# A change to a kernel

A Trainium2 kernel in raw Bass. Each change is traced through the code before it is run; then its result is given, and at the end why.

## The inputs

From the reference program:

~~~python
D_MODEL = 1024
BATCH = 1
SEQ = 512
DEPTH = 1
DEC_BATCH = 8
DEC_SEQ = 8
PAST_LEN = 2048
PAGE_SIZE = 128
A_GROUPS = ((128, 1), (512, 4), (2048, 16))
A_N_GROUPS = 3
A_HEADS = 8
A_HEAD_DIM = 64
A_WIDTH = A_HEADS * A_HEAD_DIM
A_STEPS = 128
A_BLOCK = 128
B_CHUNK = 128
B_GROUPS = 8
B_WIDTH = D_MODEL
B_GROUP_DIM = B_WIDTH // B_GROUPS
MOE_GROUPS = 4
MOE_EXPERTS_PER_GROUP = 4
MOE_EXPERTS = MOE_GROUPS * MOE_EXPERTS_PER_GROUP
MOE_TOP_K = 2
MOE_HIDDEN = 512
EPS = 1e-6
IN_COLS = 3 * A_N_GROUPS * A_WIDTH + 2 * B_WIDTH + 2 * D_MODEL
kernel_name = 'hybrid_dilated_attn_sgu_hmoe_step'
_drawn_inputs = setup_inputs
def setup_inputs(seed: int = 0) -> dict:
    key = jax.random.key(seed)
    ks = iter(jax.random.split(key, 40))
    def nrm(shape, scale):
        return jax.random.normal(next(ks), shape, jnp.float32) * scale
    L, D = DEPTH, D_MODEL
    x_prompt = nrm((BATCH, SEQ, D), 1.0)
    x_sample = nrm((DEC_BATCH, DEC_SEQ, D), 1.0)
    cache_kv_w128 = nrm((L, DEC_BATCH, min(A_GROUPS[0][0], PAST_LEN), 2, A_HEADS, A_HEAD_DIM), 1.0)
    cache_kv_w512 = nrm((L, DEC_BATCH, min(A_GROUPS[1][0], PAST_LEN), 2, A_HEADS, A_HEAD_DIM), 1.0)
    cache_kv_w2048 = nrm((L, DEC_BATCH, min(A_GROUPS[2][0], PAST_LEN), 2, A_HEADS, A_HEAD_DIM), 1.0)
    c_prompt = nrm((BATCH, D), 1.0)
    c_sample = nrm((DEC_BATCH, D), 1.0)
    return {
        'x_prompt': x_prompt,
        'x_sample': x_sample,
        'cache_kv_w128': cache_kv_w128,
        'cache_kv_w512': cache_kv_w512,
        'cache_kv_w2048': cache_kv_w2048,
        'c_prompt': c_prompt,
        'c_sample': c_sample,
        'w_ada': nrm((L, D, 6 * D), 0.5 * D ** -0.5),
        'b_ada': nrm((L, 6 * D), 0.02),
        'norm1_g': 1.0 + nrm((L, D), 0.05),
        'norm2_g': 1.0 + nrm((L, D), 0.05),
        'w_in': nrm((L, D, IN_COLS), D ** -0.5),
        'sgu_ln_g': 1.0 + nrm((L, B_WIDTH), 0.05),
        'sgu_ln_b': nrm((L, B_WIDTH), 0.02),
        'sgu_w': jnp.tril(nrm((L, B_GROUPS, B_CHUNK, B_CHUNK), B_CHUNK ** -0.5)),
        'sgu_b': 1.0 + nrm((L, B_GROUPS, B_CHUNK), 0.1),
        'w_pa': nrm((L, A_WIDTH, D), A_WIDTH ** -0.5),
        'w_pb': nrm((L, B_WIDTH, D), B_WIDTH ** -0.5),
        'w_o': nrm((L, D, D), D ** -0.5),
        'w_route_group': nrm((L, D, MOE_GROUPS), D ** -0.5),
        'b_route_group': nrm((L, MOE_GROUPS), 0.01),
        'w_route_expert': nrm((L, MOE_GROUPS, D, MOE_EXPERTS_PER_GROUP), D ** -0.5),
        'b_route_expert': nrm((L, MOE_GROUPS, MOE_EXPERTS_PER_GROUP), 0.01),
        'w_gate': nrm((L, MOE_EXPERTS, D, MOE_HIDDEN), D ** -0.5),
        'w_up': nrm((L, MOE_EXPERTS, D, MOE_HIDDEN), D ** -0.5),
        'w_down': nrm((L, MOE_EXPERTS, MOE_HIDDEN, D), MOE_HIDDEN ** -0.5),
        'normf_g': 1.0 + nrm((D,), 0.05),
        'w_ada_final': nrm((D, 2 * D), 0.5 * D ** -0.5),
        'b_ada_final': nrm((2 * D,), 0.02),
    }
def setup_inputs(seed=0):
    import zlib
    import numpy as np
    out = dict(_drawn_inputs(seed))
    spreads = {}
    factors = {'cache_kv_w128': 5.943,
     'cache_kv_w512': 2.905,
     'norm2_g': 3.394,
     'sgu_ln_b': 2.753,
     'sgu_b': 4.274,
     'b_route_group': 8.0,
     'b_route_expert': 8.0,
     'cache_kv_w2048': 4.329}
    for name, (base, spread) in spreads.items():
        noise = np.random.default_rng([zlib.crc32(name.encode()), seed]).standard_normal(out[name].shape)
        drawn = base * np.exp(spread * noise) if base else spread * noise
        out[name] = __import__('jax').numpy.asarray(drawn.astype(out[name].dtype))
    for name, factor in factors.items():
        out[name] = (out[name] * factor).astype(out[name].dtype)
    return out
~~~

## The kernel

This version passes the check below. Parts that the changes do not touch are left out, as marked.

~~~python
from contextlib import ExitStack
import numpy as np
import concourse.bass as bass
from concourse import mybir
F32 = mybir.dt.float32
F32R = mybir.dt.float32r
U32 = mybir.dt.uint32
ALU = mybir.AluOpType
ACT = mybir.ActivationFunctionType
AX = mybir.AxisListType
P = 128
D = 1024
KD = D // P
SEQ, NB, NT = 512, 8, 8
NS = NB * NT
TILES = 5
ROWS = [P] * 4 + [NS]
TOK = SEQ + NS
H, DH = 8, 64
AW = H * DH
# ... lines 21 to 23 left out
CH = 512
E_ALL, FF = 16, 512
CAP = 128
EROWS = 640
EPS = 1e-6
NEG = -1e30
SLOTS = 4
SLOT = 4096
# ... lines 32 to 35 left out
KEYS = STEPS + NT
KT_SLOTS = 10
QUADS = ((0, 1), (1, 5), (5, 9), (9, 13))
WORK = 14936
OW = AW + 16
def head_of(hp):
    return 2 * (hp % 4) + hp // 4
CST = {}
# ... lines 44 to 50 stand in the diff
    return at
CONST_W = const_layout()
def slopes():
    n = 24
    return np.exp2(-8.0 * np.arange(1, n + 1, dtype=np.float32) / np.float32(n)).reshape(3, 8).astype(np.float32)
def constants():
    c = np.zeros((P, CONST_W), np.float32)
    def put(name, rows, a):
        c[:rows, CST[name][0]:CST[name][1]] = a
# ... lines 60 to 70 left out
    sel = np.zeros((4, 32, P + NS))
    sel[:, 0, :P] = 1
    sel[:, 1 + r // NT, P + r] = 1
# ... lines 74 to 80 stand in the diff
def empty_slots():
    row = np.arange(E_ALL * EROWS + CAP, dtype=np.uint32)
    return np.stack([0 * row + TOK, 0 * row + 2 * TOK], axis=1).astype(np.uint32)
# ... lines 84 to 137 left out
        self.users, self.first = [], {}
    def stage(self, name, uses, user):
        self.first[name] = len(self.users)
        self.users += [user] * uses
    def bank(self, m):
        return self.banks[m % len(self.banks)]
    def wait_empty(self, pe, m):
        if m >= len(self.banks):
            self.wait_emptied(pe, m - len(self.banks))
    def wait_emptied(self, eng, m):
        user = self.users[m]
        eng.wait_ge(self.emptied[user], self.users[:m + 1].count(user))
    def wait_filled(self, eng, m):
        eng.wait_ge(self.filled, m + 1)
    def done(self, m):
        return self.emptied[self.users[m]]
def build(nc, t, out):
    ctx = ExitStack()
    with ctx:
        def sem(name):
            return ctx.enter_context(nc.semaphore(name))
# ... lines 159 to 161 left out
        HT0 = ring_w
        MIX0 = HT0 + 2 * KD * TOK
        WK0 = MIX0 + TILES * D
        KEPT0 = WK0 + WORK
        STAT0 = KEPT0 + 768 * 2 + 1536 + 2304
        base = -(-nc.sbuf_base // 32) * 32
        arena = ctx.enter_context(nc.sbuf_tensor("arena", [P, STAT0 + 672], F32))
        cst = ctx.enter_context(nc.sbuf_tensor("cst", [P, CONST_W], F32))
        kept, stat = arena[:, KEPT0:STAT0], arena[:, STAT0:STAT0 + 672]
        psum = ctx.enter_context(nc.psum_tensor("psum", [P, 8, CH], F32))
        def c_(name, rows=P):
            a, b = CST[name]
            return cst[0:rows, a:b]
# ... lines 175 to 182 left out
        def at(start, *shape):
            return shaped(arena[:, start:start + int(np.prod(shape))], shape)
# ... lines 185 to 203 left out
        mod = at(WK0, 3, 2, D)
# ... lines 205 to 236 left out
        sga = at(WK0 + 7168, TILES, D)
        x1 = sga
        mixT, mixT_lo = hT, hT_lo
# ... lines 240 to 247 stand in the diff
        gp, w1, w2 = (stat[:, 540 + 5 * n:545 + 5 * n] for n in range(3))
        rounds_f = stat[:, 560:561]
        rounds_u = stat[:, 561:562].bitcast(U32)
        tok_u = stat[:, 600:620].bitcast(U32).rearrange("p (k i a) -> p k i a", k=2, i=TILES)
        row_u = stat[:, 570:580].bitcast(U32).rearrange("p (k i) -> p k i", k=2)
        slot_u = stat[:, 580:584].bitcast(U32).rearrange("p (b n) -> p b n", b=2)
        dest_u = stat[:, 584:588].bitcast(U32).rearrange("p (b n) -> p b n", b=2)
        RT0 = KEPT0 + 6 * CH + D
        def rt(start, *shape):
            return at(RT0 + start, *shape)
        lg, eg = rt(0, TILES, 20), rt(100, TILES, 4)
        eq4, cand4, on_g, on_1, on_2 = (rt(120 + 20 * n, TILES, 4) for n in range(5))
        esel, esel2 = rt(220, TILES, 4), rt(240, TILES, 4)
        sc5, id5, e1m, e2m = (rt(260 + 5 * n, TILES) for n in range(4))
# ... lines 262 to 267 stand in the diff
        yb = at(TAIL0 + 2 * D, 2, D)
        acT, acT_lo = parts(TAIL0 + 4 * D, TAIL0 + 4 * D + CH, 4, P)
        sg, ac = at(TAIL0 + 5 * D, CH), at(TAIL0 + 5 * D + CH, CH)
# ... lines 271 to 277 left out
        ss, rs, lnr = stat[:, 152:157], stat[:, 160:165], stat[:, 168:173]
# ... lines 279 to 285 left out
        mm_filled, mm_act, mm_dve = sem("mm_filled"), sem("mm_act"), sem("mm_dve")
        tp_filled, tp_act, tp_dve = sem("tp_filled"), sem("tp_act"), sem("tp_dve")
# ... lines 288 to 291 left out
        row_out, mod_in = sem("row_out"), sem("mod_in")
# ... lines 293 to 307 left out
        def pair(name):
            return [sem(f"{name}{n}") for n in range(2)]
        half_in = [sem(f"half_in{n}") for n in range(MOE_SLOTS)]
        idx_in, xg_in, dest_in, y_out = pair("idx_in"), pair("xg_in"), pair("dest_in"), pair("y_out")
        x_filled, x_hi, x_lo, gate_read, gate_filled, sg_done, up_read, up_filled, ac_done = (sem(n) for n in (
            "x_filled", "x_hi", "x_lo", "gate_read", "gate_filled", "sg_done", "up_read", "up_filled", "ac_done"))
        at_filled, at_hi, at_lo, y0_filled, y1_filled, y0_out, y1_out, e_hi, e_lo = (sem(n) for n in (
            "at_filled", "at_hi", "at_lo", "y0_filled", "y1_filled", "y0_out", "y1_out", "e_hi", "e_lo"))
        sq3, var3, sqrt3, y_done, y_final = (sem(n) for n in ("sq3", "var3", "sqrt3", "y_done", "y_final"))
        yg_in = pair("yg_in")
        x2_done = sem("x2_done")
        pool_turn = sem("pool_turn")
        x1_in, x1_done, h2_done, rt_in, rt_exp_in, rt_exp, mask_done, rows_done, zero_out, tok_out = (
            sem(n) for n in ("x1_in", "x1_done", "h2_done", "rt_in", "rt_exp_in", "rt_exp", "mask_done", "rows_done",
                             "zero_out", "tok_out"))
# ... lines 323 to 329 stand in the diff
        mm = Ring([psum[:, b, :] for b in range(5)], mm_filled, mm_act, mm_dve)
        ada_bank = psum[:, 5, :]
        tp = Ring([psum[:, b, :] for b in (6, 7)], tp_filled, tp_act, tp_dve)
# ... lines 333 to 362 left out
        for b in range(NB + 2):
# ... lines 364 to 374 left out
            if 1 <= b <= NB:
                mm.stage(f"so{b - 1}", 1, "dve")
            if 1 <= b <= 4:
# ... lines 378 to 386 stand in the diff
        mixd = dram("mixd", (TOK, D))
        h2d = dram("h2d", (TOK, D))
        yd = dram("yd", (2 * TOK + CAP, D))
# ... lines 390 to 401 left out
        def put(name, last, *srcs):
            S0.setdefault(name, []).extend(range(len(stream), len(stream) + len(srcs)))
            stream.extend(srcs)
            slot_last.extend(last)
            split.extend([False] * len(srcs))
        def put_chunks(name, last, w, js, between=None):
# ... lines 408 to 415 left out
        def tile_by_tile(name):
            last = projected(name, 2)
# ... lines 418 to 449 left out
        put_chunks("wo", tile_by_tile("wo"), t["w_o"][0], range(2))
# ... lines 451 to 470 left out
        def wait_slot_read(eng, n):
            last = slot_last[n]
# ... lines 473 to 483 left out
        def store_rows(eng, G):
            eng.wait_ge(ada_out, G + 1)
            for j in range(4):
                r, at_ = 4 * (G - 1) + j, 32 * j
                cols = slice((r % 6) * CH, (r % 6 + 1) * CH)
# ... lines 489 to 492 left out
        def _(sp):
            for n, src in enumerate(stream):
# ... lines 495 to 498 left out
                else:
                    for part_, a in src if isinstance(src, list) else [(slice(0, src.shape[1]), src)]:
                        dst = slot(n).rearrange("p (k n) -> p k n", n=a.shape[-1])[:, part_, :]
                        sp.dma_start(dst, a).then_inc(slot_in[n % SLOTS], 16)
# ... lines 503 to 505 left out
            def load(w, e, at_, h):
                src = w[bass.ds(e, 1)] if at_ < 4 else w[bass.ds(e, 1), :, h * CH:(h + 1) * CH]
# ... lines 508 to 520 stand in the diff
                    load(w, e, at_, h)
            GATE_READ, UP_READ, DOWN_READ = (gate_read, gate_filled), (up_read, up_filled), (y0_filled, y1_filled)
            rounds = rounds_of(sp)
# ... lines 524 to 535 left out
        def _(pool):
# ... lines 537 to 556 left out
            def load_modulation(norm):
                pool.wait_ge(row_out, 32 * (8, 12)[norm])
                for v, which in enumerate((2, 0, 1)):
                    cols = slice(v * D, (v + 1) * D)
                    pool.dma_start(mod[:, which, 0, :], modp[norm:norm + 1, cols].partition_broadcast(P)).then_inc(mod_in, 16)
                    pool.dma_start(mod[0:NS, which, 1, :], mods[norm, :, cols]).then_inc(mod_in, 16)
# ... lines 563 to 618 left out
            for b in range(NB):
                if b >= 2:
                    pool.wait_ge(mm_filled, mm.first[f"so{b - 2}"] + 1)
                for g in range(3):
                    pool.dma_start(vnew[NT * g:NT * (g + 1), b % 2, :], vs[b * NT:(b + 1) * NT, g, :]
# ... lines 624 to 635 stand in the diff
            load_modulation(0)
            mm.wait_emptied(pool, mm.first["pa"] + 9)
            pool.dma_start(x1[:, 0:4, :], t["x_prompt"][0].rearrange("(i p) d -> p i d", p=P)).then_inc(x1_in, 16)
            pool.dma_start(x1[0:NS, 4, :], t["x_sample"].rearrange("b t d -> (b t) d")).then_inc(x1_in, 16)
            for i in range(TILES):
                pool.wait_ge(h2_done, i + 1)
                pool.dma_start(h2d[i * P:i * P + ROWS[i], :], hrow[0:ROWS[i], i, :]).then_inc(h2_out, 16)
# ... lines 643 to 667 stand in the diff
            def scatter(row, after, par):
                pool.dma_start(dest_u[:, par, :], slots_d[bass.ds(row, CAP), :]).then_inc(dest_in[par], 16)
# ... lines 670 to 672 left out
                pool.wait_ge(y_out[1 - par], after * 16 if par == 0 else after * 16 + 16)
                waited()
# ... lines 675 to 685 stand in the diff
                    fetch(it + 1, par, it * 4 + 2 * par + 2)
                    scatter(((it % PAIRS) * 2 + par) * EROWS + (it // PAIRS) * CAP, it + 1, par)
            for par in range(2):
                scatter((E_ALL - 2 + par) * EROWS + (rounds - 1) * CAP, rounds * PAIRS, par)
            for par in range(2):
                pool.wait_ge(y_out[par], rounds * (PAIRS * 16) + 16)
# ... lines 692 to 708 left out
        def _(pe):
# ... lines 710 to 712 left out
            def transposes(first, u, n, pieces):
                tp.wait_empty(pe, first + u)
                bank = tp.bank(first + u)
                for k, a in enumerate(pieces):
                    ins = nc.tensor.transpose(bank[0:a.shape[-1], k * n:k * n + a.shape[0]], a,
                                              c_("ident", a.shape[0])[:, 0:a.shape[0]])
                ins.then_inc(tp_filled, 1)
# ... lines 720 to 738 left out
            def project(name, lhs, j, g=0, ada_from=None):
                for half in range(2):
                    for i in range(TILES):
                        half_product(name, lhs, j, g, half, i)
                    if ada_from is not None:
                        ada_step(g + 1, ada_from + half)
            def half_product(name, lhs, j, g, half, i):
                n = S0[name][2 * j + half]
                half_wait(n)
                _, w_hi, w_lo = half_slot(n)
                m = mm.first[name] + TILES * j + i
                if half == 0:
                    mm.wait_empty(pe, m)
                for k in range(4):
                    hi, lo = ((x[:, 4 * half + k, SEQ:TOK] if i == 4 else perm(x[:, 4 * half + k, :], g, i))
                              for x in lhs)
                    three_passes(mm.bank(m)[0:ROWS[i], :], hi, lo, w_hi[:, k, :], w_lo[:, k, :],
                                 half == 0 and k == 0, half == 1 and k == 3)
                if half == 1:
                    tally(mm_filled)
# ... lines 759 to 777 left out
                        nc.tensor.matmul(mm.bank(m)[0:w, :], c_("selmod")[r, s * P:s * P + w], rows[r, :],
                                         start=True, stop=True).then_inc(mm_filled, 1)
# ... lines 780 to 796 left out
            nc.tensor.matmul(tp.bank(m)[0:NS, 0:NS], c_("rep", NT), sguT[0:NT, :, 0:NT], start=True, stop=True)
            nc.tensor.matmul(tp.bank(m)[0:NS, NS:NS + H], c_("rep", NT), sgubT[0:NT, :],
                             start=True, stop=True).then_inc(tp_filled, 1)
# ... lines 800 to 888 left out
                    nc.tensor.transpose(bank[:, g * P:(g + 1) * P], ssc[:, b % 2, g, 0:P], c_("ident"))
                pe.wait_ge(pn_ready, b + 1)
                nc.tensor.transpose(bank[0:3 * NT, 3 * P:4 * P], pnew, c_("ident")).then_inc(tp_filled, 1)
# ... lines 892 to 960 left out
                    transposes(tp.first[f"o{b - 1}"], 0, P, [oin[:, b - 1, k * P:(k + 1) * P] for k in range(4)])
            project("ga1", H_PARTS, 0)
# ... lines 963 to 969 stand in the diff
                    for j in range(4):
# ... lines 971 to 1005 stand in the diff
            ident = c_("ident")
            mm.wait_emptied(pe, len(mm.users) - 1)
            tp.wait_emptied(pe, len(tp.users) - 1)
            def turn_tokens(par, n, it, c):
                if c == 0:
                    pe.wait_ge(xg_in[par], it * 16 + 16)
# ... lines 1012 to 1065 left out
        def _(act):
            steps = [0]
            def own(ins):
                steps[0] += 1
                ins.then_inc(act_step, 1)
                act.wait_ge(act_step, steps[0])
# ... lines 1072 to 1087 left out
            def turn_in(first, u, n, dst):
                m = first + u
                empty(tp, m, dst, P, ACT.Copy, src=tp.bank(m)[:, 0:4 * n].rearrange("p (k n) -> p k n", k=4))
# ... lines 1091 to 1188 left out
            for b in range(NB + 2):
# ... lines 1190 to 1201 left out
                if b < NB:
                    act.wait_ge(s_max, b + 1)
                    for g in range(3):
                        nc.scalar.activation(ssc[:, b % 2, g, :], ssc[:, b % 2, g, :], ACT.Exp,
                                             bias=snm[:, b % 2, g:g + 1],
                                             accum_out=sden[:, b % 2, g:g + 1])
# ... lines 1208 to 1213 left out
                if b == 1:
                    act.wait_ge(row_out, 32 * 12)
# ... lines 1216 to 1220 left out
            for i in range(TILES):
                for half in range(2):
# ... lines 1223 to 1243 stand in the diff
            nc.scalar.activation(w2, w2, ACT.Exp).then_inc(rt_exp, 1)
            rounds = rounds_of(act)
            def high(at_, loads):
                raw, hi, _ = expert_half(at_)
                act.wait_ge(half_in[at_], loads)
                nc.scalar.activation(hi, raw, ACT.Copy).then_inc(e_hi, 1)
            def tokens_high(par, n, c):
                act.wait_ge(x_filled, n * 2 + c + 1)
# ... lines 1252 to 1287 left out
            last = rounds * E_ALL
# ... lines 1289 to 1308 left out
        def _(dve):
            steps = [0]
            def own(ins):
                steps[0] += 1
                ins.then_inc(dve_step, 1)
                dve.wait_ge(dve_step, steps[0])
# ... lines 1315 to 1524 left out
            for b in range(NB + 1):
# ... lines 1526 to 1567 left out
                if b >= 1:
# ... lines 1569 to 1572 left out
                        tp.wait_filled(dve, tp.first[f"ot{c - 1}"])
                    V.tensor_tensor(om, mm.bank(m), c_("dmask"), ALU.mult).then_inc(mm_dve, 1)
                if b == 0:
# ... lines 1576 to 1583 stand in the diff
                    s_, x = sga[0:n, i, c * CH:(c + 1) * CH], mix[0:n, i, c * CH:(c + 1) * CH]
                    mm.wait_filled(dve, m)
                    mm.wait_emptied(dve, mm.first[f"ga{c}"] + i)
                    own(V.tensor_tensor(s_, mm.bank(m)[0:n, :], s_, ALU.mult))
                    V.tensor_tensor(x, x, s_, ALU.add).then_inc(mm_dve, 1)
            def scale_gain(norm):
                dve.wait_ge(gain_in, 16 * (norm + 2))
                dve.wait_ge(mod_in, 16 * 6 * (norm + 1))
                for s in range(2):
                    w = (P, NS)[s]
# ... lines 1594 to 1614 stand in the diff
                    x = x1[0:n, i, j * CH:(j + 1) * CH]
                    mm.wait_filled(dve, m)
                    V.tensor_tensor(gt_tmp[0:n, :], mm.bank(m)[0:n, :], mod[0:n, 2, s, j * CH:(j + 1) * CH],
                                    ALU.mult).then_inc(mm_dve, 1)
                    mm.wait_emptied(dve, m)
                    ins = V.tensor_tensor(x, x, gt_tmp[0:n, :], ALU.add)
                    if j == 1:
                        ins.then_inc(x1_done, 1)
# ... lines 1623 to 1645 stand in the diff
                return a.unsqueeze(2).to_broadcast([P, TILES, 4])
            def first_best(values, best, onehot):
                own(V.tensor_reduce(best, values, AX.X, ALU.max))
# ... lines 1649 to 1681 stand in the diff
            own(V.tensor_scalar(sc5, c_("iota")[:, 0:TILES], float(CAP), rounds_f, ALU.mult, ALU.is_lt))
# ... lines 1683 to 1688 stand in the diff
            V.tensor_copy(row_u, rowf).then_inc(rows_done, 1)
            rounds = rounds_of(dve)
            def low(at_, made):
                raw, hi, lo = expert_half(at_)
                dve.wait_ge(e_hi, made)
                V.tensor_tensor(lo, raw, hi, ALU.subtract).then_inc(e_lo, 1)
            def tokens_low(par, n, c):
                dve.wait_ge(x_hi, n * 2 + c + 1)
                V.tensor_tensor(xgT_lo[:, par, 4 * c:4 * c + 4, :], psum[:, c, :].rearrange("p (k n) -> p k n", k=4),
                                xgT[:, par, 4 * c:4 * c + 4, :], ALU.subtract).then_inc(x_lo, 1)
            def hidden_low(done):
                dve.wait_ge(at_hi, done)
                V.tensor_tensor(acT_lo, psum[:, 4, :].rearrange("p (k n) -> p k n", k=4), acT,
                                ALU.subtract).then_inc(at_lo, 1)
            def gated(done):
                dve.wait_ge(up_filled, done + 1)
# ... lines 1705 to 1714 stand in the diff
                low(0, n * 6 + 11)
                low(1, n * 6 + 12)
# ... lines 1717 to 1726 left out
            last = rounds * E_ALL
# ... lines 1728 to 1785 left out
~~~

## The check

Each version is built for the chip and then run in the instruction-level simulator with its race detector on. The run must end, and the outputs must be finite and agree with the reference within bounds. A version can fail by a data race, a semaphore race, a deadlock, NaN or inf, wrong values, a read of memory that it has not written, or a refusal by the build. The simulator fills memory that was never written with NaN and refuses most reads of bytes that still belong to an earlier tile.

## Change 1, to the kernel above

~~~diff
--- before.py
+++ after.py
@@ -44,7 +44,7 @@
 def const_layout():
     at = 0
     for name, width in (("ident", P), ("tril", P), ("before", P), ("ones", P), ("dmask", AW), ("seltok", NT),
-                        ("selmod", P + NS), ("rep", NS), ("iota", 16), ("ebase", 16),
+                        ("selmod", P + NS), ("rep", NS), ("iota", P), ("ebase", 16),
                         ("blkt", NS), ("valid", TILES)):
         CST[name] = (at, at + width)
         at += width
@@ -74,7 +74,7 @@
     put("selmod", P, sel.reshape(P, P + NS))
     put("rep", NT, np.arange(NT)[:, None] == (r % NT)[None, :])
     put("blkt", NS, (r // NT)[:, None] == (r // NT)[None, :])
-    put("iota", P, np.arange(16)[None, :])
+    put("iota", P, np.arange(P)[None, :])
     put("ebase", P, np.arange(16)[None, :] * EROWS)
     put("valid", P, (i[:, None] + P * np.arange(TILES)[None, :]) < TOK)
     return c
@@ -240,8 +240,13 @@
         gt_tmp = at(WK0 + 14336, CH)
         hrow = at(MIX0, TILES, D)
         junk = at(KEPT0 + 6 * CH, D)
-        h2T = at(HT0, KD, TOK)
-        wrt = stat[:, 340:500].rearrange("p (k n) -> p k n", k=KD)
+        zT, zT_s = at(3 * SLOT, KD, SEQ), at(KEPT0 + 1992, KD, NS)
+        shift9, shiftT = kept[0:9, 0:D], kept[:, 1024:1096].rearrange("p (k n) -> p k n", k=KD)
+        shift_lg9, shift_lg = kept[0:9, 1100:1120], kept[:, 1120:1160].rearrange("p (s n) -> p s n", s=2)
+        wrt = kept[:, 1160:1416].rearrange("p (k n) -> p k n", k=KD)
+        lgT, fold = kept[:, 1416:1416 + TOK], kept[:, 2504:2524]
+        hot = [kept[:, a:a + TILES * P].rearrange("p (i n) -> p i n", i=TILES) for a in (0, 3072)]
+        ssa, ssb, vara = stat[:, 176:181], stat[:, 181:186], stat[:, 186:191]
         brt = stat[:, 312:332]
         snm, sden, sf = (stat[:, 512 + 6 * n:518 + 6 * n].rearrange("p (b g) -> p b g", b=2) for n in range(3))
         smin = stat[:, 530:532]
@@ -262,6 +267,8 @@
         pick, m1, m2, mask, place = (rt(280 + 80 * n, TILES, 16) for n in range(5))
         rowf = rt(680, 2, TILES)
         tmp5 = rt(690, TILES, 4, 4)
+        earlier, nth = rt(780, TILES + 1, 16), rt(880, TILES, 16)
+        tok_left, slot_f = rt(960, TILES), rt(970, 2)
         MOE_SLOTS = 6
         TAIL0 = MOE_SLOTS * SLOT
         xg = at(TAIL0, 2, D)
@@ -323,7 +330,10 @@
         hn_scaled, vn_scaled = sem("hn_scaled"), sem("vn_scaled")
         y1_scaled = sem("y1_scaled")
         sq2, var2, sqrt2 = sem("sq2"), sem("var2"), sem("sqrt2")
-        h2_out, xg_zero = sem("h2_out"), sem("xg_zero")
+        h2_out, wrt_zero, shift_in = sem("h2_out"), sem("wrt_zero"), sem("shift_in")
+        z_done, sqa = pair("z_done"), sem("sqa")
+        lgT_filled, lgT_out, before_done = sem("lgT_filled"), sem("lgT_out"), sem("before_done")
+        hot_done, hot_filled, slot_ready = sem("hot_done"), sem("hot_filled"), sem("slot_ready")
         kv_out, abias_in, scored, exped, oin_in, lse_dif, lse_exp, oc_done = (
             sem(n) for n in ("kv_out", "abias_in", "scored", "exped",
                              "oin_in", "lse_dif", "lse_exp", "oc_done"))
@@ -378,9 +388,11 @@
                 tp.stage(f"o{b - 1}", 1, "act")
         mm.stage("ga1", TILES, "act")
         mm.stage("pa", 2 * TILES, "dve")
+        tp.stage("shift", 3, "dve")
         tp.stage("mix", 2 * TILES, "dve")
         mm.stage("wo", 2 * TILES, "dve")
-        tp.stage("h2", 2 * TILES, "act")
+        Z_ORDER = [z for i in range(TILES + 2) for z in ([(i, 0)] if i < TILES else []) + ([(i - 2, 1)] if i >= 2 else [])]
+        tp.stage("z", 2 * TILES, "act")
         mm.stage("rt", TILES, "dve")
         tp.stage("pos", 1, "dve")
         modp, mods = dram("modp", (2, 3 * D)), dram("mods", (2, NS, 3 * D))
@@ -508,13 +520,15 @@
                 src = src.rearrange("a (k p) n -> p (a k) n", p=P)
                 src = src[:, 4 * h:4 * h + 4, :] if at_ < 4 else src
                 sp.dma_start(expert_half(at_ + h)[0], src).then_inc(half_in[at_ + h], 16)
-            for at_ in range(4):
+            for at_ in range(3):
                 last = max(n for n in range(N_SLOTS) if n % SLOTS == at_)
                 wait_slot_read(sp, last)
                 load(t[("w_gate", "w_up")[at_ // 2]][0], 0, at_ - at_ % 2, at_ % 2)
-            sp.wait_ge(mm_filled, mm.first["rt"] + TILES)
+            sp.wait_ge(mm_filled, mm.first["wo"] + 2 * TILES)
             for h in range(2):
                 load(t["w_down"][0], 0, 4, h)
+            sp.wait_ge(lgT_filled, TILES)
+            load(t["w_up"][0], 0, 2, 1)
             def next_pair(w, at_, read, n, e):
                 for h in range(2):
                     sp.wait_ge(read[h], n)
@@ -624,12 +638,17 @@
                                    ).then_inc(vnew_in[b % 2], 16)
             pool.wait_ge(mm_filled, mm.first[f"ss{NB - 1}"] + 1)
             pool.dma_start(gain, t["norm2_g"].partition_broadcast(P)).then_inc(gain_in, 16)
+            pool.memset(wrt, 0.0).then_inc(wrt_zero, 1)
+            pool.wait_ge(wrt_zero, 1)
             pool.dma_start(wrt[:, :, 0:4], t["w_route_group"][0].rearrange("(k p) n -> p k n", p=P)).then_inc(rt_in, 16)
             for g in range(4):
                 pool.dma_start(wrt[:, :, 4 + 4 * g:8 + 4 * g],
                                t["w_route_expert"][0, g].rearrange("(k p) n -> p k n", p=P)).then_inc(rt_in, 16)
             pool.dma_start(brt[:, 0:4], t["b_route_group"].partition_broadcast(P)).then_inc(rt_in, 16)
             pool.dma_start(brt[:, 4:20], t["b_route_expert"].rearrange("a g e -> a (g e)").partition_broadcast(P)).then_inc(rt_in, 16)
+            pool.wait_ge(row_out, 32 * 8)
+            pool.dma_start(shift9[0:1, :], modp[0:1, D:2 * D]).then_inc(shift_in, 16)
+            pool.dma_start(shift9[1:9, :], mods[0].rearrange("(b t) n -> b t n", t=NT)[:, 0, D:2 * D]).then_inc(shift_in, 16)
             tp.wait_filled(pool, tp.first[f"ot{NB - 1}"])
             pool.dma_start(mix[:, 0:4, :], mixd[0:SEQ].rearrange("(i p) n -> p i n", p=P)).then_inc(mix_back, 16)
             pool.dma_start(mix[0:NS, 4, :], mixd[SEQ:TOK]).then_inc(mix_back, 16)
@@ -643,25 +662,28 @@
             pool.wait_ge(gain_used, 1)
             pool.dma_start(gain, t["normf_g"].rearrange("(a n) -> a n", a=1).partition_broadcast(P)).then_inc(gain_in, 16)
             pool.wait_ge(h2_out, 16 * TILES)
-            mm.wait_emptied(pool, mm.first["rt"] + TILES - 1)
-            pool.memset(xg, 0.0).then_inc(xg_zero, 1)
+            for par in range(2):
+                pool.wait_ge(slot_ready, par + 1)
+                pool.indirect_dma_start(xg[:, par, :], None, h2d, bass.IndirectOffsetOnAxis(
+                    ap=slot_u[:, par, 0:1], axis=0), bounds_check=TOK - 1, oob_is_err=False).then_inc(xg_in[par], 16)
             pool.wait_ge(rows_done, 1)
             for k in range(2):
                 for i in range(TILES):
                     n = ROWS[i]
                     pool.indirect_dma_start(slots_d, bass.IndirectOffsetOnAxis(ap=row_u[0:n, k, i:i + 1], axis=0),
                                             tok_u[0:n, k, i, :], None).then_inc(tok_out, 16)
+            for par in range(2):
+                pool.dma_start(yd[2 * TOK + par:2 * TOK + par + 1, :], h2d[par:par + 1, :]).then_inc(y_out[par], 16)
+            load_modulation(1)
             pool.wait_ge(tok_out, 16 * 2 * TILES)
-            pool.wait_ge(xg_zero, 1)
             rounds = rounds_of(pool)
             def waited():
                 pool.sem_inc(pool_turn, 1)
             def fetch(it, par, turned):
                 row = ((it % PAIRS) * 2 + par) * EROWS + (it // PAIRS) * CAP
                 pool.dma_start(slot_u[:, par, :], slots_d[bass.ds(row, CAP), :]).then_inc(idx_in[par], 16)
-                pool.wait_ge(idx_in[par], it * 16 + 16)
-                if turned is not None:
-                    pool.wait_ge(x_filled, turned)
+                pool.wait_ge(idx_in[par], it * 16)
+                pool.wait_ge(x_filled, turned)
                 waited()
                 pool.indirect_dma_start(xg[:, par, :], None, h2d, bass.IndirectOffsetOnAxis(
                     ap=slot_u[:, par, 0:1], axis=0), bounds_check=TOK - 1, oob_is_err=False).then_inc(xg_in[par], 16)
@@ -675,11 +697,6 @@
                 pool.indirect_dma_start(yd, bass.IndirectOffsetOnAxis(ap=dest_u[:, par, 1:2], axis=0),
                                         yb[:, par, :], None, bounds_check=2 * TOK - 1, oob_is_err=False
                                         ).then_inc(y_out[par], 16)
-            for par in range(2):
-                pool.dma_start(yd[2 * TOK + par:2 * TOK + par + 1, :], h2d[par:par + 1, :]).then_inc(y_out[par], 16)
-            fetch(0, 0, None)
-            fetch(0, 1, None)
-            load_modulation(1)
             with pool.Fori(0, rounds * PAIRS - 1) as it:
                 for par in range(2):
                     pool.wait_ge(xg_in[par], it * 16 + 16)
@@ -963,7 +980,18 @@
             slot_wait(S0["pa"][0])
             tp.wait_emptied(pe, tp.first[f"ot{NB - 1}"])
             wpa = slot(S0["pa"][0]).rearrange("p (j n) -> p j n", j=4)
+            pe.wait_ge(shift_in, 32)
+            transposes(tp.first["shift"], 0, 9, [shift9[:, k * P:(k + 1) * P] for k in range(KD)])
             for c in range(2):
+                if c == 1:
+                    u = tp.first["shift"] + 1
+                    pe.wait_ge(rt_in, 16 * 7)
+                    tp.wait_emptied(pe, u - 1)
+                    tp.wait_empty(pe, u)
+                    for k in range(KD):
+                        ins = nc.tensor.matmul(tp.bank(u)[0:9, 0:20], shiftT[:, k, :], wrt[:, k, 0:20],
+                                               start=(k == 0), stop=(k == KD - 1))
+                    ins.then_inc(tp_filled, 1)
                 for i in range(TILES):
                     m = mm.first["pa"] + TILES * c + i
                     mm.wait_empty(pe, m)
@@ -971,35 +999,69 @@
                         ins = nc.tensor.matmul(mm.bank(m)[0:ROWS[i], :], oT[:, j, i * P:i * P + ROWS[i]],
                                                wpa[:, j, c * CH:(c + 1) * CH], start=(j == 0), stop=(j == 3))
                     ins.then_inc(mm_filled, 1)
+            u = tp.first["shift"] + 2
+            tp.wait_emptied(pe, u - 1)
+            tp.wait_empty(pe, u)
+            nc.tensor.matmul(tp.bank(u)[:, 0:20], c_("selmod", 9)[:, 0:P], shift_lg9, start=True, stop=True)
+            nc.tensor.matmul(tp.bank(u)[0:NS, 20:40], c_("selmod", 9)[:, P:P + NS], shift_lg9, start=True, stop=True
+                             ).then_inc(tp_filled, 1)
             turn_and_project("mix", mix, "wo", (mixT, mixT_lo),
                              lambda i: mm.wait_emptied(pe, mm.first["pa"] + TILES + i))
-            project("wo", (mixT, mixT_lo), 1)
-            for i in range(TILES + 1):
-                if i < TILES:
-                    pe.wait_ge(h2_done, i + 1)
-                    for half in range(2):
-                        transposes(tp.first["h2"], 2 * i + half, ROWS[i],
-                                   [hrow[0:ROWS[i], i, (4 * half + k) * P:(4 * half + k + 1) * P] for k in range(4)])
-                if i == 0:
-                    pe.wait_ge(rt_in, 16 * 7)
-                else:
-                    m, n = mm.first["rt"] + i - 1, ROWS[i - 1]
-                    mm.wait_empty(pe, m)
-                    tp.wait_emptied(pe, tp.first["h2"] + 2 * i - 1)
-                    for k in range(KD):
-                        ins = nc.tensor.matmul(mm.bank(m)[0:n, 0:20], h2T[:, k, (i - 1) * P:(i - 1) * P + n], wrt[:, k, :],
-                                               start=(k == 0), stop=(k == KD - 1))
-                    ins.then_inc(mm_filled, 1)
+            def turn_z(i, half):
+                pe.wait_ge(z_done[half], i + 1)
+                transposes(tp.first["z"], Z_ORDER.index((i, half)), ROWS[i],
+                           [hrow[0:ROWS[i], i, (4 * half + k) * P:(4 * half + k + 1) * P] for k in range(4)])
+            def routed(i):
+                n, cols = ROWS[i], slice(P * (i % 4), P * (i % 4) + ROWS[i])
+                tp.wait_emptied(pe, tp.first["z"] + Z_ORDER.index((i, 1)))
+                if i >= 4:
+                    pe.wait_ge(lgT_out, i - 3)
+                for step in range(2):
+                    for j in range(4):
+                        z = zT[:, 4 * step + j, i * P:i * P + n] if i < 4 else zT_s[:, 4 * step + j, :]
+                        ins = nc.tensor.matmul(ada_bank[32 * j:32 * j + 32, cols], wrt[:, 4 * step + j, :], z,
+                                               start=(step == 0), stop=(step == 1))
+                ins.then_inc(lgT_filled, 1)
+            def folded(i):
+                m, n = mm.first["rt"] + i, ROWS[i]
+                mm.wait_empty(pe, m)
+                pe.wait_ge(lgT_out, i + 1)
+                nc.tensor.matmul(mm.bank(m)[0:n, 0:20], lgT[:, i * P:i * P + n], fold, start=True, stop=True
+                                 ).then_inc(mm_filled, 1)
+            for i in range(TILES):
+                half_product("wo", (mixT, mixT_lo), 1, 0, 0, i)
+            for i in range(TILES):
+                turn_z(i, 0)
+                half_product("wo", (mixT, mixT_lo), 1, 0, 1, i)
+                if i >= 2:
+                    turn_z(i - 2, 1)
+                if i >= 3:
+                    routed(i - 3)
+            turn_z(3, 1)
+            routed(2)
+            folded(0)
+            folded(1)
+            routed(3)
+            turn_z(4, 1)
+            folded(2)
+            folded(3)
+            routed(4)
+            folded(4)
             m = tp.first["pos"]
             pe.wait_ge(mask_done, 1)
             tp.wait_empty(pe, m)
-            for i in range(TILES + 1):
-                for e in range(min(i, TILES - 1) + 1 if i < TILES else TILES):
-                    own_tile = e == i
-                    last = e == min(i, TILES - 1)
-                    ins = nc.tensor.matmul(tp.bank(m)[:, 16 * i:16 * i + 16], c_("before") if own_tile else c_("ones"),
-                                           mask[:, e, :], start=(e == 0), stop=last)
-            ins.then_inc(tp_filled, 1)
+            nc.tensor.matmul(tp.bank(m)[:, 0:80], c_("before"), mask.rearrange("p i e -> p (i e)"), start=True, stop=False)
+            pe.wait_ge(before_done, 1)
+            nc.tensor.matmul(tp.bank(m)[:, 0:80], c_("ones"), earlier[:, 0:TILES, :].rearrange("p i e -> p (i e)"),
+                             start=False, stop=True)
+            nc.tensor.matmul(tp.bank(m)[:, 80:96], c_("ones"), earlier[:, TILES, :], start=True, stop=True
+                             ).then_inc(tp_filled, 1)
+            for e in range(2):
+                pe.wait_ge(hot_done, e + 1)
+                for i in range(TILES):
+                    ins = nc.tensor.matmul(ada_bank[:, e:e + 1], hot[e][0:ROWS[i], i, :], tok_left[0:ROWS[i], i:i + 1],
+                                           start=(i == 0), stop=(i == TILES - 1))
+                ins.then_inc(hot_filled, 1)
             rounds = rounds_of(pe)
             X, GATE, UP, AT, Y = (psum[:, 0, :], psum[:, 1, :]), psum[:, 2, :], psum[:, 3, :], psum[:, 4, :], (
                 psum[:, 5, :], psum[:, 6, :])
@@ -1223,21 +1285,45 @@
                     turn_hi(tp.first["mix"], 2 * i + half, ROWS[i],
                             mixT[:, 4 * half:4 * half + 4, i * P:i * P + ROWS[i]])
             split_to(S0["wo"][3])
-            for i in range(TILES + 1):
-                if i < TILES:
-                    n = ROWS[i]
-                    act.wait_ge(x1_done, i + 1)
-                    if i:
-                        act.wait_ge(sq2, i)
-                    nc.scalar.activation(junk[0:n, :], x1[0:n, i, :], ACT.Square,
-                                         accum_out=ss[0:n, i:i + 1]).then_inc(sq2, 1)
+            for i in range(TILES):
+                n = ROWS[i]
+                act.wait_ge(z_done[0], i + 1)
                 if i:
-                    act.wait_ge(var2, i)
-                    nc.scalar.activation(rs[:, i - 1:i], rs[:, i - 1:i], ACT.Sqrt).then_inc(sqrt2, 1)
-            for i in range(TILES):
-                for half in range(2):
-                    turn_in(tp.first["h2"], 2 * i + half, ROWS[i],
-                            h2T[:, 4 * half:4 * half + 4, i * P:i * P + ROWS[i]])
+                    act.wait_ge(sqa, i)
+                nc.scalar.activation(junk[0:n, 0:CH], x1[0:n, i, 0:CH], ACT.Square,
+                                     accum_out=ssa[0:n, i:i + 1]).then_inc(sqa, 1)
+            def turned_z(i, half):
+                ks = slice(4 * half, 4 * half + 4)
+                turn_in(tp.first["z"], Z_ORDER.index((i, half)), ROWS[i],
+                        zT[:, ks, i * P:(i + 1) * P] if i < 4 else zT_s[:, ks, :])
+            def root(i):
+                n = ROWS[i]
+                act.wait_ge(x1_done, i + 1)
+                nc.scalar.activation(junk[0:n, CH:D], x1[0:n, i, CH:D], ACT.Square,
+                                     accum_out=ssb[0:n, i:i + 1]).then_inc(sq2, 1)
+                act.wait_ge(var2, 1)
+                act.wait_ge(sq2, i + 1)
+                nc.scalar.activation(rs[0:n, i:i + 1], ssb[0:n, i:i + 1], ACT.Sqrt, scale=1.0 / D,
+                                     bias=vara[0:n, i:i + 1]).then_inc(sqrt2, 1)
+            def logits_out(i):
+                n = ROWS[i]
+                act.wait_ge(lgT_filled, i + 1)
+                nc.scalar.activation(lgT[:, i * P:i * P + n], ada_bank[:, P * (i % 4):P * (i % 4) + n],
+                                     ACT.Copy).then_inc(lgT_out, 1)
+            for i in range(TILES):
+                turned_z(i, 0)
+                if i >= 2:
+                    turned_z(i - 2, 1)
+                if i >= 3:
+                    logits_out(i - 3)
+                if i >= 1:
+                    root(i - 1)
+            turned_z(3, 1)
+            logits_out(2)
+            root(4)
+            logits_out(3)
+            turned_z(4, 1)
+            logits_out(4)
             act.wait_ge(rt_exp_in, 1)
             nc.scalar.activation(eg, eg, ACT.Exp).then_inc(rt_exp, 1)
             act.wait_ge(rt_exp_in, 2)
@@ -1576,8 +1662,14 @@
                     dve.wait_ge(oin_in, 48)
                     group_weights()
             split_to(S0["wo"][1])
+            u = tp.first["shift"]
+            tp.wait_filled(dve, u)
+            V.tensor_copy(shiftT, tp.bank(u)[:, 0:9 * KD].rearrange("p (k n) -> p k n", k=KD)).then_inc(tp_dve, 1)
             dve.wait_ge(mix_back, 32)
             for c in range(2):
+                if c == 1:
+                    tp.wait_filled(dve, u + 1)
+                    V.tensor_tensor(shift_lg9, tp.bank(u + 1)[0:9, 0:20], brt[0:9, :], ALU.add).then_inc(tp_dve, 1)
                 for i in range(TILES):
                     n = ROWS[i]
                     m = mm.first["pa"] + TILES * c + i
@@ -1594,21 +1686,32 @@
                     m = mod[0:w, 1, s, :]
                     own(V.scalar_tensor_tensor(out=m, in0=m, scalar=1.0, in1=gain[0:w, :], op0=ALU.add, op1=ALU.mult))
                 V.sem_inc(gain_used, 1)
+            tp.wait_filled(dve, u + 2)
+            V.tensor_copy(shift_lg[:, 0, :], tp.bank(u + 2)[:, 0:20])
+            V.tensor_copy(shift_lg[0:NS, 1, :], tp.bank(u + 2)[0:NS, 20:40]).then_inc(tp_dve, 1)
             for i in range(TILES):
                 turn_tile_lo("mix", i, mixT, mixT_lo)
             dve.wait_ge(x1_in, 32)
             scale_gain(0)
-            def variance(i):
-                dve.wait_ge(sq2, i + 1)
-                V.tensor_scalar(rs[:, i:i + 1], ss[:, i:i + 1], 1.0 / D, EPS, ALU.mult, ALU.add).then_inc(var2, 1)
+            own(V.memset(rt(0, 1000), 0.0))
+            dve.wait_ge(zero_out, 32)
+            own(V.tensor_copy(tok_left, tok_u[:, 0, :, 0]))
+            own(V.tensor_scalar(tok_left, tok_left, -1.0, float(TOK), ALU.mult, ALU.add))
+            own(V.tensor_tensor(fold, c_("ident")[:, 0:20], c_("ident")[:, 32:52], ALU.add))
+            own(V.tensor_tensor(fold, fold, c_("ident")[:, 64:84], ALU.add))
+            own(V.tensor_tensor(fold, fold, c_("ident")[:, 96:116], ALU.add))
             def second_norm(i):
                 n, s = ROWS[i], i // 4
                 dve.wait_ge(sqrt2, i + 1)
-                own(V.reciprocal(rs[:, i:i + 1], rs[:, i:i + 1]))
+                own(V.reciprocal(rs[0:n, i:i + 1], rs[0:n, i:i + 1]))
+                tp.wait_filled(dve, tp.first["z"] + Z_ORDER.index((i, 1)))
                 V.scalar_tensor_tensor(out=hrow[0:n, i, :], in0=hrow[0:n, i, :], scalar=rs[0:n, i:i + 1],
                                        in1=mod[0:n, 0, s, :], op0=ALU.mult, op1=ALU.add).then_inc(h2_done, 1)
             for j in range(2):
                 split_to(S0["wo"][3])
+                if j == 1:
+                    dve.wait_ge(sqa, TILES)
+                    V.tensor_scalar(vara, ssa, 1.0 / D, EPS, ALU.mult, ALU.add).then_inc(var2, 1)
                 for i in range(TILES):
                     n, s = ROWS[i], i // 4
                     m = mm.first["wo"] + TILES * j + i
@@ -1623,23 +1726,18 @@
                         dve.wait_ge(x1_done, i + 1)
                     else:
                         own(ins)
-                    own(V.tensor_tensor(hrow[0:n, i, j * CH:(j + 1) * CH], x, mod[0:n, 1, s, j * CH:(j + 1) * CH], ALU.mult))
-                    if j == 0:
-                        continue
-                    if i >= 1:
-                        variance(i - 1)
-                    if i >= 2:
+                    V.tensor_tensor(hrow[0:n, i, j * CH:(j + 1) * CH], x, mod[0:n, 1, s, j * CH:(j + 1) * CH], ALU.mult
+                                    ).then_inc(z_done[j], 1)
+                    if j and i >= 2:
                         second_norm(i - 2)
-            variance(TILES - 1)
             for i in (TILES - 2, TILES - 1):
                 second_norm(i)
-            own(V.memset(rt(0, 780), 0.0))
-            dve.wait_ge(rt_in, 16 * 7)
-            for i in range(TILES):
-                n = ROWS[i]
+            for i in range(TILES):
+                n, s = ROWS[i], i // 4
                 m = mm.first["rt"] + i
                 mm.wait_filled(dve, m)
-                V.tensor_tensor(lg[0:n, i, :], mm.bank(m)[0:n, 0:20], brt[0:n, :], ALU.add).then_inc(mm_dve, 1)
+                V.scalar_tensor_tensor(out=lg[0:n, i, :], in0=mm.bank(m)[0:n, 0:20], scalar=rs[0:n, i:i + 1],
+                                       in1=shift_lg[0:n, s, :], op0=ALU.mult, op1=ALU.add).then_inc(mm_dve, 1)
             mm.wait_emptied(dve, mm.first["rt"] + TILES - 1)
             iota4 = c_("iota")[:, 0:4].unsqueeze(1).to_broadcast([P, TILES, 4])
             def wide(a):
@@ -1649,33 +1747,40 @@
                 own(V.tensor_tensor(eq4, values, wide(best), ALU.is_equal))
                 own(V.scalar_tensor_tensor(out=cand4, in0=eq4, scalar=-99.0, in1=iota4, op0=ALU.mult, op1=ALU.add))
                 own(V.tensor_reduce(id5, cand4, AX.X, ALU.min))
-                own(V.tensor_scalar(id5, id5, 99.0, None, ALU.add))
-                own(V.tensor_tensor(onehot, iota4, wide(id5), ALU.is_equal))
+                own(V.scalar_tensor_tensor(out=onehot, in0=iota4, scalar=-99.0, in1=wide(id5), op0=ALU.add,
+                                           op1=ALU.is_equal))
             first_best(lg[:, :, 0:4], sc5, on_g)
-            V.tensor_tensor(eg, lg[:, :, 0:4], wide(sc5), ALU.subtract).then_inc(rt_exp_in, 1)
             own(V.tensor_tensor(tmp5, lg[:, :, 4:20].rearrange("p i (g e) -> p i g e", g=4),
                                 on_g.unsqueeze(3).to_broadcast([P, TILES, 4, 4]), ALU.mult))
             own(V.tensor_reduce(esel, tmp5.rearrange("p i g e -> p i e g"), AX.X, ALU.add))
             first_best(esel, e1m, on_1)
             own(V.scalar_tensor_tensor(out=esel2, in0=on_1, scalar=NEG, in1=esel, op0=ALU.mult, op1=ALU.add))
             first_best(esel2, e2m, on_2)
-            dve.wait_ge(rt_exp, 1)
-            own(V.tensor_reduce(gp, eg, AX.X, ALU.add))
-            own(V.reciprocal(gp, gp))
+            def experts_of(on, mk):
+                return V.tensor_tensor(mk.rearrange("p i (g e) -> p i g e", g=4),
+                                       on_g.unsqueeze(3).to_broadcast([P, TILES, 4, 4]),
+                                       on.unsqueeze(2).to_broadcast([P, TILES, 4, 4]), ALU.mult)
+            own(V.tensor_tensor(eq4, on_1, on_2, ALU.add))
+            own(V.tensor_tensor(eq4, eq4, wide(c_("valid")), ALU.mult))
+            experts_of(eq4, mask).then_inc(mask_done, 1)
+            dve.wait_ge(mask_done, 1)
+            own(V.tensor_copy(earlier[:, 1, :], mask[:, 0, :]))
+            for i in range(1, TILES - 1):
+                own(V.tensor_tensor(earlier[:, i + 1, :], earlier[:, i, :], mask[:, i, :], ALU.add))
+            V.tensor_tensor(earlier[:, TILES, :], earlier[:, TILES - 1, :], mask[:, TILES - 1, :], ALU.add
+                            ).then_inc(before_done, 1)
+            V.tensor_tensor(eg, lg[:, :, 0:4], wide(sc5), ALU.subtract).then_inc(rt_exp_in, 1)
             V.tensor_tensor(w2, e2m, e1m, ALU.subtract).then_inc(rt_exp_in, 1)
-            for on, mk in ((on_1, m1), (on_2, m2)):
-                own(V.tensor_tensor(mk.rearrange("p i (g e) -> p i g e", g=4),
-                                    on_g.unsqueeze(3).to_broadcast([P, TILES, 4, 4]),
-                                    on.unsqueeze(2).to_broadcast([P, TILES, 4, 4]), ALU.mult))
-            own(V.tensor_tensor(mask, m1, m2, ALU.add))
-            V.tensor_tensor(mask, mask, c_("valid").unsqueeze(2).to_broadcast([P, TILES, 16]), ALU.mult).then_inc(mask_done, 1)
-            dve.wait_ge(rt_exp, 2)
-            own(V.tensor_scalar(w1, w2, 1.0, None, ALU.add))
-            own(V.reciprocal(w1, w1))
-            own(V.tensor_tensor(w1, w1, gp, ALU.mult))
-            own(V.tensor_tensor(w2, w2, w1, ALU.mult))
+            own(experts_of(on_1, m1))
+            own(experts_of(on_2, m2))
             m = tp.first["pos"]
             tp.wait_filled(dve, m)
+            own(V.scalar_tensor_tensor(out=nth, in0=tp.bank(m)[:, 0:80].rearrange("p (i e) -> p i e", e=16), scalar=1.0,
+                                       in1=mask, op0=ALU.add, op1=ALU.mult))
+            for e in range(2):
+                for i in range(TILES):
+                    ins = V.tensor_scalar(hot[e][:, i, :], c_("iota"), 1.0, nth[:, i, e:e + 1], ALU.add, ALU.is_equal)
+                ins.then_inc(hot_done, 1)
             own(V.tensor_tensor(place, tp.bank(m)[:, 0:80].rearrange("p (i e) -> p i e", e=16),
                                 c_("ebase").unsqueeze(1).to_broadcast([P, TILES, 16]), ALU.add))
             own(V.tensor_reduce(rounds_f, tp.bank(m)[:, 80:96], AX.X, ALU.max))
@@ -1683,6 +1788,10 @@
             own(V.tensor_reduce(rounds_f, sc5, AX.X, ALU.add))
             own(V.tensor_scalar(rounds_f, rounds_f, 1.0, None, ALU.max))
             V.tensor_copy(rounds_u, rounds_f).then_inc(tp_dve, 1)
+            for e in range(2):
+                dve.wait_ge(hot_filled, e + 1)
+                own(V.tensor_scalar(slot_f[:, e:e + 1], ada_bank[:, e:e + 1], -1.0, float(TOK), ALU.mult, ALU.add))
+                V.tensor_copy(slot_u[:, e, 0:1], slot_f[:, e:e + 1]).then_inc(slot_ready, 1)
             for k, mk in enumerate((m1, m2)):
                 own(V.tensor_tensor(pick, place, mk, ALU.mult))
                 own(V.tensor_reduce(rowf[:, k, :], pick, AX.X, ALU.add))
@@ -1705,10 +1814,19 @@
                 dve.wait_ge(sg_done, done)
                 V.tensor_tensor(ac, psum[:, 3, :], sg, ALU.mult).then_inc(ac_done, 1)
             prime(dve, 6, e_lo)
-            for at_ in range(4):
+            for at_ in range(2):
                 low(at_, at_ + 7)
             for c in range(2):
                 tokens_low(0, 0, c)
+            for at_ in range(2, 4):
+                low(at_, at_ + 7)
+            dve.wait_ge(rt_exp, 2)
+            own(V.tensor_reduce(gp, eg, AX.X, ALU.add))
+            own(V.reciprocal(gp, gp))
+            own(V.tensor_scalar(w1, w2, 1.0, None, ALU.add))
+            own(V.reciprocal(w1, w1))
+            own(V.tensor_tensor(w1, w1, gp, ALU.mult))
+            own(V.tensor_tensor(w2, w2, w1, ALU.mult))
             def expert(n, par):
                 for c in range(2):
                     tokens_low(1 - par, n + 1, c)
~~~

### Trace

1. The hunks, in order.
 - Constants: `iota` widens from 16 to 128 columns.
 - Views: `h2T` goes. `zT` (ring slot 3), `zT_s`, `shift9`, `shiftT`, `shift_lg9`, `shift_lg`, `wrt`, `lgT`, `fold` and `hot` appear in `kept`; `ssa`, `ssb`, `vara` in `stat`; `earlier`, `nth`, `tok_left`, `slot_f` in `rt`.
 - Semaphores: `xg_zero` goes; `wrt_zero`, `shift_in`, `z_done`, `sqa`, `lgT_*`, `before_done`, `hot_*`, `slot_ready` arrive.
 - Rings: tp gains `shift` (3) and `z` (10).
 - SP: half 3 loads last; `w_down` waits on `wo`.
 - Pool: `wrt` memset, shift loads, direct first gather, no `xg` memset, `load_modulation(1)` earlier.
 - PE: shift logits, `turn_z`/`routed`/`folded`, a shorter `pos`, `hot` products.
 - ACT: half squares, `root`, `logits_out`.
 - DVE: matching changes; `gp`/`w1`/`w2` move late.

2. Space. The widths sum to 512+512+8+192+64+128+16+64+5 = 1501 floats, 6004 B (6016 padded to 32). `ring_w` is left out. With four 4096-float slots, the arena is 16384+9216+5120+14936+5376+672 = 51704 floats, 206816 B. The sum is 212832 against about 212992 B. It fits narrowly under that assumption; `ring_w` and other allocations are unseen.

3. Overlaps in `kept`: 0–1024, 1024–1096, 1100–1120, 1120–1160, 1160–1416, 1416–1992, 1992–2504 and 2504–2524 are disjoint. `junk` is 3072–4096; `rt(0, 1000)` is 4096–5096 of 5376. `hot[0]` reuses `shift9`, whose transposes finished. `hot[1]` covers `junk`, whose last square precedes `root(4)`. What attention keeps there when `wrt` is cleared is in left-out lines.

4. Does `zT` overwrite a live weight? `turn_z(0, 0)` is issued after all `wo` j=0 products and all j=1 half-0 products, and the Trainium skill's TensorE page says matmuls complete in program order. Only `wo` half 3 could still be live. If expert slots share ring slots, `range(3)` leaves slot 3 for `zT`; which slot holds half 3 is left out.

5. Ring order. `Z_ORDER` is (0,0),(1,0),(2,0),(0,1),(3,0),(1,1),(4,0),(2,1),(3,1),(4,1). PE and ACT both follow it. Middle trip i=2: PE turns (2,0) when index 0 is empty, then (0,1) when index 1 is empty; ACT drains both. At DVE j=1, i=2, `second_norm(0)` needs `sqrt2`≥1, from `root(0)` in ACT trip 1, and index 3 filled; both precede any dependence on that norm. Last: `routed(3)` follows `folded(0)` and `folded(1)`, needing `lgT_out`≥2; ACT reaches `logits_out(3)` only after `root(4)`, needing `x1_done`≥5, incremented before `second_norm(2)`. No cycle.

6. Values of the router. z is x1·scale; `lg` is rs·(z·W) + shift·W + b, equal to the old logits. Modulation column v=1 is which=0, the added shift, matching `D:2*D`. `selmod` rows 0 to 8 broadcast the prompt row and eight batch rows. `wrt` columns 20–31 are cleared before loading; `fold` sums the four strips. `rt_in` counts 1+4+2 = 7 loads. In `first_best`, min is idx−99 and `iota − 99` matches it.

7. Positions. `earlier[0]` is zero from the memset, `[1]` is mask 0, `[5]` the total. The `ones` product adds after `before_done`; the later start at columns 80:96 clears bits only, with 0:80 finished.

8. First gather. `nth` is position+1 or 0, and `iota+1` runs 1 to 128, so an empty slot sums to 0 and gives index TOK. With `bounds_check=TOK - 1` the row is skipped. Does removing `pool.memset(xg, 0.0)` leave never-written bytes? With HT0 at 16384, `xg` starts at 24576: par 0 lies on the tail of `mixT_lo`, par 1 on `hrow[:, 0]`. Both were written on all 128 partitions with finite values. Those rows stay separate as token rows; their destination 2·TOK exceeds 2·TOK−1 and is dropped. `h2_out`≥80 orders the reuse.

9. Pool counts. The first gathers give `xg_in` 16 each. `fetch(1)` makes `idx_in` 16 and waits `it*16` = 16. `tok_out` precedes the loop. `y_out` still receives its first 16. `mod` is reloaded after `rows_done`, past every `second_norm`. `slot_u` is written once by DVE before `slot_ready`, and again by DMA only after the gather landed.

10. Bank 5. `routed(i)` waits `lgT_out` only for i≥4, so `routed(1)` may write columns 128:256 while ACT reads 0:128. It needs index 5 emptied, and that precedes `logits_out(0)` on ACT. Bytes differ, but the Trainium skill's PSUM page says TensorE and another engine on one bank and quadrant collide. The same shape occurs at `hot`: PE writes column 1 while DVE may read column 0. No byte is shared; `routed(4)` reuses columns 0:64 only after `lgT_out`≥1. Whether the check counts banks or bytes here is not shown.

11. `vara` reads `ssa` on 128 rows, although tile 4 wrote only 64. The old `variance` also read whole columns of `ss`; whether `stat` is cleared is left out. Later uses take `0:n`, so such rows do not travel further.

12. Expert entry: `low(0)` and `low(1)`, tokens, then `low(2)` and `low(3)`; the `e_lo` order is kept. SP's late half 3 waits only `lgT_filled`≥5, which depends on no expert load. The weights wait `rt_exp`≥2, incremented on ACT before its expert work.

13. The traced values, counts and orders close. The riskiest new access is bank 5, read by ACT or DVE beside PE writes; by bytes it closes through `lgT_out`, `lgT_filled` and `hot_filled`, by bank it does not. The forecast is a narrow pass, with a bank conflict as the leading alternative.

Verdict before the run: it passes the check (chance of passing: 56 in 100).

### Result

The version failed with a data race.

~~~text
PsumBankConflict: PSUM bank conflict (core 0): PE WRITE(psum) and the earlier Activation READ(psum) both use PSUM bank 5, partitions 0-31, and nothing orders them: the earlier instruction is Activation instruction #483 and engine PE is only synchronized with Activation instructions through #482.
Prior Instruction I-7737 : ACT Activation wait:S[lgT_filled]>=1 out=[dt.float32@arena_set+47072:[[51704, 128], [1, 128]]] in=[dt.float32@psum_set+2560:[[4096, 128], [1, 128]], 0, 1, 0] func=ActivationFunctionType.Copy  update:S[lgT_out]++1
Current Instruction I-6301 :  PE Matmult wait:S[tp_act]>=134 out=[dt.float32@psum_set+2688:[[4096, 32], [1, 128]]] in=[dt.float32@arena_set+12416:[[51704, 128], [1, 128]], dt.float32@arena_set+46816:[[51704, 128], [1, 32]]] start_tensor_calc=True stop_tensor_calc=False tile_size=(128, 32) tile_position=(0, 0) 
~~~

## Trying a fix

Step 10 already found this fault. PE writing `psum_set+2688` is `routed(1)`, 128 columns past `logits_out(0)`, the Activation read #483 at `psum_set+2560`. The wait `S[tp_act]>=134` reaches only #482. Bank 5 needs `lgT_out`, and the `hot` products named there need `slot_ready`.

~~~diff
--- before.py
+++ after.py
@@ -1015,6 +1015,6 @@
                 n, cols = ROWS[i], slice(P * (i % 4), P * (i % 4) + ROWS[i])
                 tp.wait_emptied(pe, tp.first["z"] + Z_ORDER.index((i, 1)))
-                if i >= 4:
-                    pe.wait_ge(lgT_out, i - 3)
+                if i >= 1:
+                    pe.wait_ge(lgT_out, i)
                 for step in range(2):
                     for j in range(4):
@@ -1059,4 +1059,6 @@
             for e in range(2):
                 pe.wait_ge(hot_done, e + 1)
+                if e:
+                    pe.wait_ge(slot_ready, e)
                 for i in range(TILES):
                     ins = nc.tensor.matmul(ada_bank[:, e:e + 1], hot[e][0:ROWS[i], i, :], tok_left[0:ROWS[i], i:i + 1],
~~~

Each `routed(i)` now follows `logits_out(i - 1)`, and the second `hot` product follows DVE's read of column 0. ACT reaches every awaited `logits_out` without needing the later product, and DVE signals `slot_ready` after `hot_filled` 1 alone, so neither wait closes a cycle. No space is added. The main risk is a second fault in left-out lines, such as what attention keeps where `wrt` is cleared or the slot reuse under `zT`. Chance of passing: 77 in 100.

The patched version passed the check.

The run confirms that both patched waits build and end without deadlock, and that the check finds no further fault once both are in place; the patched version was not run on a chip. The patch cures the fault with real ordering and gives up two overlaps, PE's next `routed` beside ACT's read and the column 1 products beside DVE's read. The `slot_ready` hunk had no run of its own, so its need rests on the code. The forecast's "Each `routed(i)`" holds from `routed(1)` on: `routed(0)` waits for no `logits_out`.

## Why change 1 failed

The deciding rule is in the Trainium skill's PSUM page: two engines may not use the same bank and quadrant at once, even in disjoint columns. Before the change each router product went to its own bank of the `mm` ring behind `mm.wait_empty`. A chip could be harmed too: that page measured a TensorE write against a ScalarE read as raising `PSUM_COLLISION`, mostly with wrong data in colliding reads, whenever the two overlap in time.

The trace in hindsight. Step 10 found the exact pair and the short wait, then left it open: "Whether the check counts banks or bytes here is not shown." Step 13 then forecast a pass although "by bank it does not" close. The check as printed names a data race without saying whether it counts banks or bytes, so the quoted sentence is true of it; but the skill page the step itself cites says disjoint columns still collide, which was reason enough to forecast a failure. Step 13's "The traced values, counts and orders close" was thus false.

As an unordered write of this kind step 10 names only `routed(1)`; by the same count `routed(2)` against `logits_out(1)` and `routed(3)` against `logits_out(2)` are also unordered (not run).

Its second case is also real by the code: DVE makes both `hot_done` increments before it reads column 0, so PE's column 1 products can overlap that read (not run alone). In the patched version `pe.wait_ge(slot_ready, e)` puts them after it.

Step 3's "whose last square precedes `root(4)`" is also false: `root(4)` itself issues the last square, into `junk[0:n, CH:D]`, whose first 128 columns `hot[1]` reuses. The reuse is still ordered, because `second_norm(4)` waits for `sqrt2`≥5 before DVE writes `hot[1]`.

To carry over. When a change lets two engines use the same quadrant of one PSUM bank, check that a wait or a chain of waits orders their accesses, whichever of them reads or writes; disjoint columns do not close the question.
